# A change to a kernel

A Trainium2 kernel in raw Bass. Each change is traced through the code before it is run; then its result is given, and at the end why.

## The inputs

From the reference program:

~~~python
D_MODEL = 1024
BATCH = 1
SEQ = 512
DEPTH = 2
GRID_W = 64
CTX_LEN = 256
N_MIXERS = 4
MIX_DIFF, MIX_GMLP, MIX_NATTEN, MIX_FOURIER = 0, 1, 2, 3
CTX_READERS = (MIX_DIFF, MIX_NATTEN)
EPS = 1e-6
NEG_INF = -1e30
ROPE_BASE = 10000.0
DA_HEADS = 8
DA_HEAD_DIM = 64
DA_V_DIM = 2 * DA_HEAD_DIM
DA_WIDTH = DA_HEADS * DA_V_DIM
DA_Q_BLOCK = 128
GM_CHUNK = 128
GM_GROUPS = 8
GM_WIDTH = 2 * D_MODEL
GM_GROUP_DIM = GM_WIDTH // GM_GROUPS
NA_HEADS = 16
NA_HEAD_DIM = D_MODEL // NA_HEADS
NA_WIDTH = NA_HEADS * NA_HEAD_DIM
NA_WIN_R = 8
NA_WIN_C = 16
NA_COL_BLOCK = 16
NA_COL_BAND = 2 * NA_COL_BLOCK
FN_GROUPS = 4
N_EXPERTS = 16
EXPERT_DIM = D_MODEL
EC_CAPACITY_FACTOR = 2
kernel_name = 'hybrid_diffusion_trunk'
_drawn_inputs = setup_inputs
def setup_inputs(seed: int = 0) -> dict:
    key = jax.random.key(seed)
    keys = iter(jax.random.split(key, 40))
    def nrm(shape, scale):
        return jax.random.normal(next(keys), shape, jnp.float32) * scale
    def gain(shape):
        return 1.0 + nrm(shape, 0.02)
    n_a, n_b, n_c, n_d = [len(range(kind, DEPTH, N_MIXERS)) for kind in range(N_MIXERS)]
    d = D_MODEL
    return {
        'x': nrm((BATCH, SEQ, d), 1.0),
        'c': nrm((BATCH, d), 1.0),
        'ctx': nrm((BATCH, CTX_LEN, d), 1.0),
        'c_ctx': nrm((d,), 1.0),
        'ada_w': nrm((DEPTH, d, 6 * d), 0.5 * d ** -0.5),
        'ada_b': nrm((DEPTH, 6 * d), 0.01),
        'mixer_norm_g': gain((DEPTH, d)),
        'moe_norm_g': gain((DEPTH, d)),
        'router_w': nrm((DEPTH, d, N_EXPERTS), d ** -0.5),
        'moe_w_gate': nrm((DEPTH, N_EXPERTS, d, EXPERT_DIM), d ** -0.5),
        'moe_w_up': nrm((DEPTH, N_EXPERTS, d, EXPERT_DIM), d ** -0.5),
        'moe_w_down': nrm((DEPTH, N_EXPERTS, EXPERT_DIM, d), EXPERT_DIM ** -0.5),
        'da_w_in': nrm((n_a, d, 3 * DA_WIDTH), d ** -0.5),
        'da_lambda_q1': nrm((n_a, DA_HEAD_DIM), 0.1),
        'da_lambda_k1': nrm((n_a, DA_HEAD_DIM), 0.1),
        'da_lambda_q2': nrm((n_a, DA_HEAD_DIM), 0.1),
        'da_lambda_k2': nrm((n_a, DA_HEAD_DIM), 0.1),
        'da_subln_g': gain((n_a, DA_V_DIM)),
        'da_w_out': nrm((n_a, DA_WIDTH, d), DA_WIDTH ** -0.5),
        'gm_w_in': nrm((n_b, d, 2 * GM_WIDTH), d ** -0.5),
        'gm_v_g': gain((n_b, GM_WIDTH)),
        'gm_w_s': nrm((n_b, GM_GROUPS, GM_CHUNK, GM_CHUNK), GM_CHUNK ** -0.5),
        'gm_b_s': 1.0 + nrm((n_b, GM_GROUPS, GM_CHUNK), 0.02),
        'gm_w_out': nrm((n_b, GM_WIDTH, d), GM_WIDTH ** -0.5),
        'na_w_in': nrm((n_c, d, 3 * NA_WIDTH), d ** -0.5),
        'na_rpb': nrm((n_c, NA_HEADS, 2 * NA_WIN_R - 1, 2 * NA_WIN_C - 1), 0.1),
        'na_w_out': nrm((n_c, NA_WIDTH, d), NA_WIDTH ** -0.5),
        'fn_w_out': nrm((n_d, d, d), d ** -0.5),
        'final_norm_g': gain((d,)),
    }
def setup_inputs(seed=0):
    import zlib
    import numpy as np
    out = dict(_drawn_inputs(seed))
    spreads = {}
    factors = {'ada_b': 3.028,
     'mixer_norm_g': 6.823,
     'moe_norm_g': 6.159,
     'da_lambda_q1': 6.556,
     'da_lambda_k1': 8.0,
     'da_lambda_q2': 6.363,
     'da_lambda_k2': 8.0,
     'da_subln_g': 8.0,
     'gm_v_g': 8.0,
     'gm_b_s': 8.0,
     'final_norm_g': 2.719}
    for name, (base, spread) in spreads.items():
        noise = np.random.default_rng([zlib.crc32(name.encode()), seed]).standard_normal(out[name].shape)
        drawn = base * np.exp(spread * noise) if base else spread * noise
        out[name] = jnp.asarray(drawn.astype(out[name].dtype))
    for name, factor in factors.items():
        out[name] = (out[name] * factor).astype(out[name].dtype)
    return out
~~~

## The kernel

This version passes the check below. Parts that the changes do not touch are left out, as marked.

~~~python
from contextlib import ExitStack
import numpy as np
import concourse.bass as bass
from concourse import mybir
F32 = mybir.dt.float32
F32R = mybir.dt.float32r
BF16 = mybir.dt.bfloat16
I32 = mybir.dt.int32
ALU = mybir.AluOpType
ACT = mybir.ActivationFunctionType
AX = mybir.AxisListType
P = 128
D = 1024
DT = D // P
SEQ = 512
TT = SEQ // P
CTX = 256
CT = CTX // P
KEYS = CTX + SEQ
KT = KEYS // P
GRID_W = 64
EPS = 1e-6
HEADS = 8
HD = 64
# ... lines 25 to 28 left out
NE = 16
CAP = 64
KB = 1024
R_C, R_CC, R_MIX, R_MOE, R_FIN, R_SUB, R_VG, R_N = 0, 8, 16, 32, 48, 56, 57, 73
def rope_tables():
# ... lines 34 to 36 left out
    rows, cols = (t // GRID_W).astype(np.float32), (t % GRID_W).astype(np.float32)
# ... lines 38 to 44 left out
def shape_constants():
    cos, sin = rope_tables()
    ident = np.eye(P, dtype=np.float32)
# ... lines 48 to 51 left out
def build(nc, ctx, t, out):
    base = 16512
# ... lines 54 to 56 left out
    def small(name, shape, dt=F32):
        a = nc.alloc_sbuf_tensor_at(name, shape, dt, offset=base + cursor[0])
        size = int(np.prod(shape[1:])) * (2 if dt == BF16 else 4)
        cursor[0] += (size + 31) // 32 * 32
        assert cursor[0] <= 26 * KB
        return a
    def sem(name):
        return ctx.enter_context(nc.semaphore(name))
    XT = at("XT", 0, [P, DT, SEQ])
    ident = small("ident", [P, P])
# ... lines 67 to 70 left out
    ones_b = small("ones_b", [P, P], BF16)
    CT1 = small("CT1", [P, R_N])
    CT2 = small("CT2", [P, 96])
    silu_c = small("silu_c", [P, DT, 32])
    MOD = small("MOD", [P, 2, 48])
    MODC = small("MODC", [P, 16])
    coef = small("coef", [P, 5, DT])
    rw = small("rw", [P, 2, DT, NE])
    lam4 = at("lam4", 120, [P, 4, HD])
    shift_rw = small("shift_rw", [P, DT, NE])
    const_lg = small("const_lg", [P, NE])
    lam_s = small("lam_s", [P, 4])
    neg_lam = small("neg_lam", [P, 1])
    subg = small("subg", [P, 1])
# ... lines 85 to 90 stand in the diff
    row_ratio = small("row_ratio", [P, 2, 2])
    sum_all = small("sum_all", [P, HEADS * TT])
    AFF = small("AFF", [P, TT, NE])
    PM = small("PM", [P, TT, NE])
    MB = small("MB", [P, TT, NE], BF16)
    LG = small("LG", [P, TT, NE])
    st4 = small("st4", [P, 2, TT])
    aff_c = small("aff_c", [P, 2])
    M8 = small("M8", [NE, 8])
    vsq = small("vsq", [P, TT, 4])
    XR = at("XR", 58, [P, TT, D])
    CR = at("CR", 74, [P, CT, D])
    CXT = at("CXT", 82, [P, DT, CTX])
# ... lines 104 to 121 left out
    QF = at("QF", 58, [P, HEADS, SEQ])
    KF = at("KF", 74, [P, HEADS, KEYS])
    VF = at("VF", 98, [P, KT, D])
    COS = at("COS", 198, [P, SEQ])
    SIN = at("SIN", 200, [P, SEQ])
    QT = at("QT", 202, [P, KEYS])
# ... lines 128 to 133 left out
    AT = [at(f"AT{i}", 150 + 3 * i, [P, KT, P]) for i in range(2)]
    E = [at(f"E{i}", 162 + 6 * i, [P, 2, KEYS]) for i in range(4)]
    OSQ = [at(f"OSQ{i}", 156 + 0.5 * i, [P, P]) for i in range(2)]
    VB = [at(f"VB{i}", (46, 157)[i], [P, KT, P]) for i in range(2)]
    OF = at("OF", 26, [P, HEADS, SEQ])
    DGA = [at("DGA0", 42, [P, TT, P]), at("DGA1", 44, [P, TT, P])]
# ... lines 140 to 155 left out
    OH = at("OH", 178, [P, TT, P])
# ... lines 157 to 160 left out
    YS = at("YS", 188, [P, D])
    YH = at("YH", 192, [P, D], F32R)
    YL = at("YL", 196, [P, D], F32R)
# ... lines 164 to 183 left out
    FG = at("FG", 26, [P, DT, SEQ])
    FO = at("FO", 42, [P, TT, D])
    FSQ = at("FSQ", 58, [P, DT, SEQ])
    ROWF = at("ROWF", 74, [P, SEQ])
    bank = [ctx.enter_context(nc.psum_tensor(f"bank{i}", [P, 512], F32)) for i in range(2)]
    sc_a = ctx.enter_context(nc.psum_tensor("sc_a", [P, 1536], F32))
    sc_b = ctx.enter_context(nc.psum_tensor("sc_b", [P, 1536], F32))
    SCP = [sc_a, sc_b]
    PB = [bank[0][:, :], bank[1][:, :]] + [s[:, 512 * i:512 * i + 512] for s in SCP for i in range(3)]
# ... lines 193 to 209 left out
    s_dve = sem("vector_chain")
# ... lines 211 to 241 left out
        def link(self, ins):
            ins.then_inc(self.s, 1)
            self.n = self.n + 1
            self.eng.wait_ge(self.s, self.n)
    HEAD_PIECES = 16
    STEP = []
    for n, extra in enumerate((3, 3, 3, 3, 4, 0)):
        STEP.append(("w", n // 2, n % 2))
        done = sum(kind == "a" for kind, _, _ in STEP)
# ... lines 251 to 254 left out
        src = t[name] if len(t[name].shape) == 1 else t[name].rearrange("a n -> (a n)")
        rows = src.rearrange("(r p) -> r p", p=P)
# ... lines 257 to 285 left out
    def pe_spread(pe, done, dg, acc, n):
        for i in range(n):
            mm = nc.tensor.matmul(acc[:, i * P:(i + 1) * P], ones[:, :], dg[:, i, :], start=True, stop=True)
        mm.then_inc(done, 1)
    def rsqrt(ch, sums, n, scale):
        v, y, a = nv[:, 0:n], ny[:, 0:n], na[:, 0:n]
        ch.link(nc.vector.tensor_scalar(v, sums, scale, EPS, ALU.mult, ALU.add))
        ch.link(nc.vector.tensor_scalar(y.bitcast(I32), v.bitcast(I32), 1, None, ALU.logical_shift_right))
        ch.link(nc.vector.tensor_scalar(y.bitcast(I32), y.bitcast(I32), -1.0, float(0x5F3759DF), ALU.mult, ALU.add))
        for _ in range(3):
            ch.link(nc.vector.tensor_tensor(a, y, y, ALU.mult))
            ch.link(nc.vector.scalar_tensor_tensor(a, a, -0.5, v, ALU.mult, ALU.mult))
            ch.link(nc.vector.scalar_tensor_tensor(y, a, 1.5, y, ALU.add, ALU.mult))
    def diagonal(dg, n, done, first=0):
# ... lines 300 to 303 left out
    def act_squares(act, N, src, sq, tokens, ready=None):
# ... lines 305 to 334 left out
    def pe_ada(pe, piece, m, landed, bank_=PB[7]):
# ... lines 336 to 341 left out
    def pe_ada_columns(pe, n, bank_=PB[7]):
# ... lines 343 to 423 left out
        for dst, src in SMALL_LOADS:
# ... lines 425 to 467 left out
    def dve_modulation(dst, r, bias, bank_=PB[7]):
        src = bank_.rearrange("p (b g r) -> p g b r", b=4, g=4)[:, :, :, r]
# ... lines 470 to 473 left out
    def dve_head(dve, ch):
# ... lines 475 to 478 left out
        for n in range(12):
            dve.wait_ge(s_xtT, n + 1)
            dst = XT[:, n, :] if n < 8 else CXT[:, 2 * (n - 8):2 * (n - 8) + 2, :].rearrange("p a n -> p (a n)")
# ... lines 482 to 493 left out
        for N, src, u, b in ((nx, XT, U0, 0), (nc_, CXT, UC0, 3)):
# ... lines 495 to 505 left out
        for N, u, n, c0, B in ((nx, U0, 0, CTX, MOD[:, 0, :]), (nc_, UC0, 1, 0, MODC[:, :])):
            for d in range(DT + 1):
# ... lines 508 to 514 left out
                if d > 0:
                    dve.wait_ge(*N("hi", d))
                    nc.vector.tensor_tensor(H0l[:, d - 1, c], u[:, d - 1, :], H0h[:, d - 1, c], ALU.subtract).then_inc(
                        N["lo"], 1)
    def dve_projections(dve):
        with dve.Fori(0, 2) as body:
            for step in range(2):
                for r in range(4):
# ... lines 523 to 528 left out
                    if kind == 0:
                        dst = QF[:, head, :].rearrange("p a n -> p (a n)")
                    else:
                        dst = KF[:, head, CTX:].rearrange("p a n -> p (a n)")
                        nc.vector.tensor_scalar(KF[:, head, 0:CTX].rearrange("p a n -> p (a n)"), QT[:, 0:CTX], 1.0, None,
                                                ALU.mult)
                    nc.vector.tensor_tensor(dst, lat, COS[:, :], ALU.mult).then_inc(s_cos, 1)
# ... lines 536 to 538 left out
                    nc.vector.tensor_tensor(dst, dst, RT[:, :], ALU.add).then_inc(s_rope, 1)
                dve.wait_ge(s_pw, body * 12 + (step * 6 + 8))
                for i, b in enumerate((6, 0, 1)):
                    dst = VF[:, 2 * i:2 * i + 2, bass.ds(body * 512 + step * 256, 256)]
                    nc.vector.tensor_scalar(dst, PB[b].rearrange("p (a n) -> p a n", a=2), 1.0, None, ALU.mult).then_inc(
# ... lines 544 to 546 left out
                dst = MOD[:, bass.ds(body, 1), c:c + 16].rearrange("p a n -> p (a n)")
                dve_modulation(dst, 0, CT2[:, bass.ds(body * 48 + c, 16)]).then_inc(s_mod, 1)
# ... lines 549 to 558 left out
    def pool_projections(pool):
        def lo(body, k):
            pool.wait_ge(s_hi, body * 12 + (k + 1))
            nc.gpsimd.tensor_tensor(st0l[k % 2][:, :, :], raww[k % RW_][:, :, :], st0h[k % 2][:, :, :],
                                    ALU.subtract).then_inc(s_lo, 1)
# ... lines 564 to 588 left out
    s_pv = sem("tile_times_v_ready")
    s_osq = sem("tile_output_copied")
    s_sub = sem("tile_squares_summed")
    PROJ_ADA = HEAD_PIECES + 64
    PROJ_PW = 2 + 24
    PV0 = 256
    SUMS0 = 384
    SLOTS = HEADS * TT
    def over_heads(eng, slot):
# ... lines 598 to 600 left out
        with eng.Fori(1, HEADS // 2 - 1) as body:
# ... lines 602 to 604 left out
        for h in range(2):
            for qt in range(TT):
                slot(HEADS - 2, h, qt)
        for qt in range(TT):
            slot(HEADS, 0, qt)
    def due(base, h, qt, late):
        if not isinstance(base, int):
            return True
        s = (base + h) * TT + qt - late
# ... lines 614 to 619 stand in the diff
        pe.wait_ge(s_mod, 5)
# ... lines 621 to 626 stand in the diff
                    pe.wait_ge(s_qkl, base * 3 + (3 * h + 3))
                if due(base, h, qt, 2):
                    pe.wait_ge(s_exp, s - 1)
                S = SCP[qt % 2]
                q = slice(qt * P, qt * P + P)
# ... lines 632 to 637 left out
            if due(base, h, qt, 3):
                pe.wait_ge(s_at, s * 2 - 4)
            if due(base, h, qt, 4):
                pe.wait_ge(s_osq, s - 3)
            if due(base, h, qt, 2):
# ... lines 643 to 654 stand in the diff
                if qt == 3:
# ... lines 656 to 662 stand in the diff
    def act_attention(act):
        act.wait_ge(s_pw, PROJ_PW)
# ... lines 665 to 670 stand in the diff
                act.wait_ge(s_tra, s - 1)
                src = PB[0].rearrange("p (a n) -> p a n", a=4)
                nc.scalar.activation(AT[qt % 2][:, 0:4, :], src, ACT.Copy).then_inc(s_at, 1)
            if due(base, h, qt, 0):
                if due(base, h, qt, 4):
                    act.wait_ge(s_trb, s - 3)
                act.wait_ge(s_bias, s + 1)
                for j in range(2):
                    ins = nc.scalar.activation(E[qt][:, j, :], SCP[qt % 2][:, j * KEYS:(j + 1) * KEYS], ACT.Exp,
                                               bias=row_bias[:, qt % 2, j:j + 1], scale=HD ** -0.5,
                                               accum_out=row_sum[:, qt % 2, j:j + 1])
                ins.then_inc(s_exp, 1)
            if due(base, h, qt, 3):
                if due(base, h, qt, 5):
                    act.wait_ge(s_sub, s - 4)
# ... lines 686 to 698 stand in the diff
        k = KF[:, head, :].rearrange("p a n -> p (a n)")
        steps = ((Qh[b][0:HD, 0, :], q[0:HD, :]), (Qh[b][HD:P, 1, :], q[HD:P, :]), (Kh[b][:, :], k))
        for n in parts:
            nc.vector.tensor_scalar(*steps[n], 1.0, None, ALU.mult).then_inc(s_qkh, 1)
    def dve_attention(dve):
        dve.wait_ge(s_rope, 1 + 16)
        dve.wait_ge(s_pw, PROJ_PW)
        dve_split_hi(slice(0, 1), 0, range(3))
        for i in range(2):
            for q in (Qh, Ql):
                nc.vector.memset(q[i][HD:P, 0, :].bitcast(F32), 0.0)
                ins = nc.vector.memset(q[i][0:HD, 1, :].bitcast(F32), 0.0)
            ins.then_inc(s_zero, 1)
        def slot(base, h, qt):
# ... lines 713 to 715 left out
            if live:
# ... lines 717 to 720 left out
                dve.wait_ge(s_rat, s * 3 - 1 if begun(base, h, qt, 1) else 1)
                nc.vector.tensor_scalar(row_bias[:, par, :], row_max[:, :], -HD ** -0.5, None, ALU.mult).then_inc(
                    s_bias, 1)
            if due(base, h, qt, 1):
# ... lines 725 to 729 left out
                dst = sum_all[:, bass.ds(s - 1, 1)]
                nc.vector.tensor_scalar(dst, row_sum[:, par, 0:1], 1.0, None, ALU.mult)
                nc.vector.reciprocal(row_ratio[:, par, 0:1], row_sum[:, par, 1:2]).then_inc(s_rat, 1)
# ... lines 733 to 742 left out
    def pool_attention(pool):
# ... lines 744 to 746 left out
        def lo(head, count, b):
            q = QF[:, head, :].rearrange("p a n -> p (a n)")
            k = KF[:, head, :].rearrange("p a n -> p (a n)")
            for n, (dst, src, hi) in enumerate(((Ql[b][0:HD, 0, :], q[0:HD, :], Qh[b][0:HD, 0, :]),
                                                (Ql[b][HD:P, 1, :], q[HD:P, :], Qh[b][HD:P, 1, :]),
                                                (Kl[b][:, :], k, Kh[b][:, :]))):
                pool.wait_ge(s_qkh, count + (n + 1))
                if n > 0:
                    pool.wait_ge(s_qkl, count + n)
                nc.gpsimd.tensor_tensor(dst, src, hi, ALU.subtract).then_inc(s_qkl, 1)
            pool.wait_ge(s_qkl, count + 3)
        def v_of_head(b, columns, count):
            nc.gpsimd.tensor_copy(VB[b][:, :, :], VF[:, :, columns]).then_inc(s_vb, 1)
            pool.wait_ge(s_vb, count)
# ... lines 761 to 776 left out
    s_dga = sem("head_factors_on_diagonal")
    s_osp = sem("head_factors_spread")
    s_on = sem("head_output_normed")
# ... lines 780 to 782 left out
    def split_piece(act, n, src, hi, landed, used, done):
# ... lines 784 to 786 left out
        nc.scalar.activation(hi, src, ACT.Copy).then_inc(done, 1)
    def sp_out_projection(sp, pieces):
        for n in pieces:
            if n == 0:
                sp.wait_ge(s_ada, PROJ_ADA)
                sp.wait_ge(s_lo, RW_ + 24)
                sp.wait_ge(s_rope, 1 + 16)
            if n == 7:
# ... lines 795 to 809 stand in the diff
            if n == 4:
                pe.wait_ge(s_on, HEADS)
            for j in range(2):
                kt = 2 * kp + j
                if chunk == 0:
                    pe.wait_ge(s_ohl, kt + 1)
                for m in range(4):
                    w = slice(m * P, m * P + P)
                    mm = three(PB[4 * (1 - chunk) + m], stoh[n % 2][:, j, w], stol[n % 2][:, j, w], OHh[:, kt, :],
                               OHl[:, kt, :], kt == 0, kt == HEADS - 1)
# ... lines 820 to 826 stand in the diff
        act.wait_ge(s_sub, SLOTS)
        act.wait_ge(s_trb, SLOTS)
        def hi(n):
# ... lines 830 to 832 left out
        for h in range(HEADS):
            act.wait_ge(s_on, h + 1)
            nc.scalar.activation(OHh[:, h, :], OF[:, h, :], ACT.Copy).then_inc(s_ohh, 1)
# ... lines 836 to 839 left out
    def pool_out_projection(pool):
        for n in range(8):
            pool.wait_ge(s_ohi, n + 1)
# ... lines 843 to 869 stand in the diff
            dve.wait_ge(s_ohh, h + 1)
            nc.vector.tensor_tensor(OHl[:, h, :], OF[:, h, :], OHh[:, h, :], ALU.subtract).then_inc(s_ohl, 1)
        dve_router_weights(ch, 0)
        dve_add_to_stream(dve, s_opw, 0, 16, (4, 0), s_xo)
    def dve_add_to_stream(dve, used, layer, gate, banks, done):
        for d in range(DT):
# ... lines 876 to 878 left out
            nc.vector.scalar_tensor_tensor(XT[:, d, :], PB[banks[d // 4] + d % 4], g, XT[:, d, :], ALU.mult,
                                           ALU.add).then_inc(done, 1)
    PAIRS = NE // 2
    PIECES = 12
    class Signals:
        KINDS = dict(
            rwc=("router_weights_ready", 3), fac=("token_factors_ready", 1), soft=("router_softmax_chain", 3), aff=("affinities_ready", 1),
            afft=("affinities_turned", 1), wk=("affinities_by_expert", 1), mask=("chosen_ready", 1),
            maskt=("chosen_turned", 1), mb=("chosen_in_bf16", 1), rank=("ranks_summed", 1),
# ... lines 888 to 898 stand in the diff
        def __init__(self, layer):
            self.layer = layer
        def __getitem__(self, name):
            return self.landed if name == "land" else self.sems[name]
        def __call__(self, name, n, slot=None):
            if name == "land":
                return self.landed[slot], n + self.layer * (PAIRS * PIECES // WR * 16)
# ... lines 906 to 917 left out
    def sp_moe(sp, L, before):
        S = ME[L]
        def load(b, r):
            name = ("moe_w_gate", "moe_w_up", "moe_w_down")[r % 6 // 2]
            src = t[name][L, bass.ds(b * 4 + r // 6, 1), r % 2 * 512:r % 2 * 512 + 512, :]
            sp.dma_start(RING[L][r % WR][:, :, :], src.rearrange("e (a p) n -> p (e a) n", p=P)).then_inc(
# ... lines 924 to 950 left out
    def pe_moe_head(pe, L, N, added):
        S, F = ME[L], FREE[L]
# ... lines 953 to 960 left out
        small = PB[F[5]]
# ... lines 962 to 972 left out
        def tokens(n):
            i, half = n % TT, n // TT
# ... lines 975 to 1011 left out
    def pe_gather(S):
        for d in range(DT):
            for j in range(TT):
# ... lines 1015 to 1024 stand in the diff
                pe.wait_ge(*S("acc", i * DT + (d - DT - 1)))
            w = slice(d * P, d * P + P)
            nc.tensor.matmul(PB[6 + d % 2], YH[:, w], SM[:, :], start=True, stop=False)
            nc.tensor.matmul(PB[6 + d % 2], YL[:, w], SM[:, :], start=False, stop=True).then_inc(S["sc"], 1)
    def pe_moe(pe, L):
        S = ME[L]
        def pair(b, c, first, last):
            i = b * 2 + c
            for a in range(2):
                for m in range(3):
                    if m == 2:
                        if a == 0:
                            if not first:
# ... lines 1038 to 1054 left out
                        elif not last:
                            pe.wait_ge(*S("oh", i + 2))
                            pe.wait_ge(*S("xsa", i + 1))
                            pe.wait_ge(*S("xsb", i + 1))
                            pe_gather(S)
                        pe.wait_ge(*S("hid", i * 2 + (a + 1)))
                        for j in range(4):
                            mm = nc.tensor.transpose(PB[3][:, j * P:j * P + P], HID[:, j * P:j * P + P], ident[:, :])
                        mm.then_inc(S["hidm"], 1)
# ... lines 1064 to 1075 stand in the diff
                            for n in range(2):
                                k = half * 4 + j
                                if m < 2:
                                    x = XS[:, k, a * 64:a * 64 + 64]
                                else:
                                    x = HIDT[:, j, half * 64:half * 64 + 64]
# ... lines 1082 to 1086 left out
        pe_scatter(pe, S, PAIRS)
    def act_moe_head(act, L, N, added):
        S, F = ME[L], FREE[L]
        act_squares(act, N, XT, SQ, SEQ, (added, lambda d: d + 1))
        act.wait_ge(*S("parts", 1))
        nc.scalar.activation(LOGC[:, :], PB[F[1]], ACT.Copy).then_inc(S["pc1"], 1)
        def tokens(n):
            act.wait_ge(*S("hb", n + 1))
            i, half = n % TT, n // TT * 512
            nc.scalar.activation(XTM[:, i, half:half + 512], PB[F[BLOCK[n % 4]]], ACT.Copy,
                                 scale=ny[:, i:i + 1]).then_inc(S["tm"], 1)
# ... lines 1098 to 1102 left out
        nc.scalar.activation(WK[:, :], PB[F[6]][0:NE, :], ACT.Copy).then_inc(S["wk"], 1)
        for n in range(1, 2 * TT):
            tokens(n)
        act_gathered(act, L, 1)
        if L == 0:
            act.wait_ge(s_ada, PROJ_ADA + 16)
# ... lines 1109 to 1115 stand in the diff
        ins.then_inc(S["xsa"], 1)
    def act_moe(act, L):
        S = ME[L]
        def pair(b, c, first, last):
            i = b * 2 + c
            for a in range(2):
                act.wait_ge(*S("used", i * PIECES + (6 * a + 2)))
                if not first or a == 1:
                    act.wait_ge(*S("hid", i * 2 + a))
                nc.scalar.activation(SG[:, :], PB[0], ACT.Silu).then_inc(S["sg"], 1)
                if a == 0:
                    act.wait_ge(*S("smt", i + 1))
                    nc.scalar.activation(SM[:, :], PB[3], ACT.Copy).then_inc(S["sm"], 1)
                    act.wait_ge(*S("afm", i + 1))
                    if not first:
                        act.wait_ge(*S("ys", i * 4))
                    for e in range(2):
                        column = PB[6][:, bass.ds(i * 2 + (e * NE + e), 1)]
                        ins = nc.scalar.activation(aff_c[:, e:e + 1], column, ACT.Copy)
                    ins.then_inc(S["afc"], 1)
                elif not last:
                    act_gathered(act, L, i + 2)
                act.wait_ge(*S("hidm", i * 2 + (a + 1)))
                nc.scalar.activation(HIDT[:, :, :], PB[3].rearrange("p (a n) -> p a n", a=4), ACT.Copy).then_inc(
                    S["hidt"], 1)
                act.wait_ge(*S("used", i * PIECES + (6 * a + 6)))
# ... lines 1142 to 1156 stand in the diff
            for a in range(2):
                ins = nc.vector.tensor_scalar(OH[:, j, a * CAP:a * CAP + CAP], slots[:, :], PM[:, j, e(a)], None,
                                              ALU.is_equal)
        ins.then_inc(S["oh"], 1)
    def dve_router_weights(ch, L):
        S = ME[L]
        n = 2 + 2 * L
        dve_coef(ch, n, MOD[:, L, 32:40], CT1[:, R_MOE + 8 * L:R_MOE + 8 * L + 8])
        for d in range(DT):
            ins = nc.vector.tensor_scalar(shift_rw[:, d, :], rw[:, L, d, :], MOD[:, L, 24 + d:25 + d], None, ALU.mult)
        ins.then_inc(S["rwc"], 1)
        nc.vector.memset(rw_pad[:, :, NE:32], 0.0)
        for d in range(DT):
            ins = nc.vector.tensor_scalar(rw_pad[:, d, 0:NE], rw[:, L, d, :], coef[:, n, d:d + 1], None, ALU.mult)
        ins.then_inc(S["rwc"], 1)
# ... lines 1172 to 1174 left out
    def dve_moe_head(dve, ch, L, N, added):
        S, F = ME[L], FREE[L]
# ... lines 1177 to 1182 left out
        for i in range(TT):
            lg = sums[:, i * NE:i * NE + NE]
            ins = nc.vector.scalar_tensor_tensor(LG[:, i, :], lg, ny[:, i:i + 1], const_lg[:, :], ALU.mult, ALU.add)
# ... lines 1186 to 1188 left out
        for i in range(TT):
            ins = nc.vector.tensor_scalar(LG[:, i, :], LG[:, i, :], st4[:, 0, i:i + 1], None, ALU.subtract)
        ins.then_inc(S["soft"], 1)
        nc.vector.tensor_copy(na[:, 0:TT], ny[:, 0:TT]).then_inc(S["fac"], 1)
# ... lines 1193 to 1195 left out
        for i in range(TT):
            ins = nc.vector.tensor_scalar(AFF[:, i, :], LG[:, i, :], st4[:, 0, i:i + 1], None, ALU.mult)
        ins.then_inc(S["aff"], 1)
        dve.wait_ge(*S("wk", 1))
        for n in range(CAP // 8):
            ch.link(nc.vector.max(M8[:, :], WK[:, :]))
            ch.link(nc.vector.match_replace(WK[:, :], M8[:, :], WK[:, :], -1.0))
# ... lines 1203 to 1208 left out
        ch.link(nc.vector.tensor_tensor(PM[:, :, :], PB[F[5]][:, 0:TT * NE].rearrange("p (a n) -> p a n", a=TT),
                                        MB[:, :, :], ALU.mult))
        dve_one_hots(S, lambda a: slice(a, a + 1))
        dve_gathered(dve, L, 1)
        if L == 0:
            dve.wait_ge(s_adt, 6)
# ... lines 1215 to 1221 stand in the diff
        ins.then_inc(S["xsb"], 1)
    def dve_moe(dve, L):
        S = ME[L]
# ... lines 1225 to 1231 stand in the diff
        def pair(b, c, first, last):
            i = b * 2 + c
            for a in range(2):
                dve.wait_ge(*S("sg", i * 2 + (a + 1)))
                dve.wait_ge(*S("used", i * PIECES + (6 * a + 4)))
                if not first or a == 1:
                    dve.wait_ge(*S("hidm", i * 2 + a))
                nc.vector.tensor_tensor(HID[:, :], PB[1], SG[:, :], ALU.mult).then_inc(S["hid"], 1)
                if a == 0 and not first:
                    add(i)
                if a == 0 and not last:
                    dve.wait_ge(*S("afm", i + 1))
# ... lines 1244 to 1253 stand in the diff
    O_PIECES = D // 512 * (GW // P // 2)
    s_gland = [sem(f"gmlp_w_landed_{i}") for i in range(RAWG)]
    s_ghi = sem("gmlp_w_hi_ready")
# ... lines 1257 to 1270 left out
    def sp_gmlp(sp):
        sp.wait_ge(*ME[0]("used", PAIRS * PIECES))
# ... lines 1273 to 1275 left out
        sp.wait_ge(*ME[0]("sc", PAIRS * DT))
        sp.wait_ge(*ME[0]("yl", PAIRS))
        for n in range(V_PIECES + U_PIECES + O_PIECES):
            if n >= RAWG:
                sp.wait_ge(s_glo, n - RAWG + 1)
            if n < V_PIECES + U_PIECES:
                c = GW + n // 4 * 512 if n < V_PIECES else (n - V_PIECES) // 4 * 512
                src = t["gm_w_in"][0, n % 4 * 256:n % 4 * 256 + 256, c:c + 512]
            else:
                m = n - V_PIECES - U_PIECES
                src = t["gm_w_out"][0, m % 8 * 256:m % 8 * 256 + 256, m // 8 * 512:m // 8 * 512 + 512]
            sp.dma_start(rawg[n % RAWG][:, :, :], src.rearrange("(a p) n -> p a n", p=P)).then_inc(
                s_gland[n % RAWG], 16)
    def pool_gmlp(pool):
        for n in range(V_PIECES + U_PIECES + O_PIECES):
            pool.wait_ge(s_ghi, n + 1)
            nc.gpsimd.tensor_tensor(stgl[n % 2][:, :, :], rawg[n % RAWG][:, :, :], stgh[n % 2][:, :, :],
                                    ALU.subtract).then_inc(s_glo, 1)
    def pe_gmlp(pe):
# ... lines 1295 to 1302 left out
        with pe.Fori(0, 2) as body:
            for c in range(2):
                if c == 1:
                    pe.wait_ge(s_wc, 2)
                for n in range(4):
                    pe.wait_ge(s_glo, body * 8 + (c * 4 + n + 1))
                    for j in range(2):
                        kt = 2 * n + j
                        pe.wait_ge(*ng("lo", kt + 1))
# ... lines 1312 to 1318 left out
        for c in range(4):
            for n in range(4):
                pe.wait_ge(s_glo, V_PIECES + c * 4 + n + 1)
                for j in range(2):
                    kt = 2 * n + j
# ... lines 1324 to 1345 left out
        for n in range(O_PIECES):
            chunk, kp = n // 8, n % 8
            pe.wait_ge(s_glo, V_PIECES + U_PIECES + n + 1)
            for j in range(2):
                kt = 2 * kp + j
                if chunk == 0:
                    pe.wait_ge(s_gl, kt + 1)
# ... lines 1353 to 1362 left out
    def act_gmlp(act):
# ... lines 1364 to 1373 left out
        for i in range(2):
            src = PB[5 + i].rearrange("p (a n) -> p a n", a=4)
            nc.scalar.activation(WST[:, 4 * i:4 * i + 4, :], src, ACT.Copy).then_inc(s_wc, 1)
        def v_tile(c, i):
# ... lines 1378 to 1380 left out
            src = PB[4 * (c % 2) + i].rearrange("p (a n) -> p a n", a=4)
            nc.scalar.activation(v, src, ACT.Gelu_apprx_tanh).then_inc(s_gel, 1)
# ... lines 1383 to 1400 left out
    def dve_gmlp(dve, ch):
# ... lines 1402 to 1406 left out
        dve.wait_ge(*ng("spread", 1))
        dve.wait_ge(*ME[0]("acc", PAIRS * DT))
        for d in range(DT + 1):
# ... lines 1410 to 1412 left out
            if d > 0:
                dve.wait_ge(*ng("hi", d))
                nc.vector.scalar_tensor_tensor(H1l[:, d - 1, :], U1[:, d - 1, :], MOD[:, 1, d - 1:d],
                                               H1h[:, d - 1, :], ALU.add, ALU.subtract).then_inc(ng["lo"], 1)
# ... lines 1417 to 1422 left out
        for f in range(GW // P):
# ... lines 1424 to 1427 left out
            for i in range(TT):
                tok = slice(i * P, i * P + P)
                ins = nc.vector.scalar_tensor_tensor(buf[:, tok], PB[4 + f % 4][:, tok], CT1[:, R_VG + f:R_VG + f + 1],
                                                     BSB[:, f // 2, :], ALU.mult, ALU.add)
            ins.then_inc(s_gt, 1)
# ... lines 1433 to 1438 left out
            nc.vector.tensor_tensor(GL[:, f, :], buf[:, :], GH[:, f, :], ALU.subtract).then_inc(s_gl, 1)
        dve_router_weights(ch, 1)
        for d in range(DT):
            if d % 4 == 0:
# ... lines 1443 to 1449 stand in the diff
    s_fo2 = sem("final_first_halves_ready")
# ... lines 1451 to 1463 stand in the diff
        dve_copy_sums(dve, nf, PB[0], ROWF)
        dve.wait_ge(*nf("sums", 1))
        rsqrt(ch, PB[1][:, 0:TT], TT, 1.0 / D)
# ... lines 1467 to 1484 stand in the diff
            sp.wait_ge(s_fo, i + 1)
            sp.wait_ge(s_fo2, i + 1)
            sp.dma_start(out[0, i * P:i * P + P, :], FO[:, i, :]).then_inc(s_out, 16)
        sp.wait_ge(s_out, TT * 16)
    def before_experts_0(sp):
        def before(r):
            if r == 0:
                sp.wait_ge(s_qkl, 3 * HEADS)
                sp.wait_ge(s_vb, HEADS)
            elif r == 4:
                sp_out_projection(sp, (7,))
                sp.wait_ge(s_ohl, HEADS)
            elif r == 5:
                sp.wait_ge(s_osp, HEADS)
# ... lines 1499 to 1549 left out
        ch = Chain(dve, s_dve)
# ... lines 1551 to 1588 left out
~~~

## The check

Each version is built for the chip and then run in the instruction-level simulator with its race detector on. The run must end, and the outputs must be finite and agree with the reference within bounds. A version can fail by a data race, a semaphore race, a deadlock, NaN or inf, wrong values, a read of memory that it has not written, or a refusal by the build. The simulator fills memory that was never written with NaN and refuses most reads of bytes that still belong to an earlier tile.

## Change 1, to the kernel above

~~~diff
--- before.py
+++ after.py
@@ -85,6 +85,8 @@
     nv = small("nv", [P, HEADS * TT])
     ny = small("ny", [P, HEADS * TT])
     na = small("na", [P, HEADS * TT])
+    fv = small("fv", [P, HEADS * TT])
+    head_f = small("head_f", [P, HEADS * TT])
     row_max = small("row_max", [P, 2])
     row_bias = small("row_bias", [P, 2, 2])
     row_sum = small("row_sum", [P, 2, 2])
@@ -614,6 +616,8 @@
         return 0 <= s < SLOTS
     def begun(base, h, qt, late):
         return not isinstance(base, int) or (base + h) * TT + qt >= late
+    def rest_bank(base):
+        return PB[3] if isinstance(base, int) and base == HEADS else PB[1]
     def pe_attention(pe):
         pe.wait_ge(s_evv, 3 + 12)
         pe.wait_ge(s_evk, 2 + 4 * 2)
@@ -621,6 +625,10 @@
         pe.wait_ge(s_zero, 1)
         def slot(base, h, qt):
             s = base * TT + (TT * h + qt)
+            rest = rest_bank(base)
+            if qt == 2 and isinstance(base, int) and base == HEADS:
+                pe_spread_head(pe, 0)
+                pe_spread_head(pe, 1)
             if due(base, h, qt, 0):
                 if qt == 0:
                     pe.wait_ge(s_qkh, base * 3 + (3 * h + 3))
@@ -643,12 +651,12 @@
                 pe.wait_ge(s_comb, s - 1)
                 src = E[(qt - 2) % 4]
                 for kt in range(KT):
-                    mm = nc.tensor.transpose(PB[kt // 4][:, kt % 4 * P:kt % 4 * P + P], src[:, 0, kt * P:kt * P + P],
+                    mm = nc.tensor.transpose((PB[0], rest)[kt // 4][:, kt % 4 * P:kt % 4 * P + P], src[:, 0, kt * P:kt * P + P],
                                              ident[:, :])
                     if kt in (3, 5):
                         mm.then_inc((s_tra, s_trb)[kt // 4], 1)
             if due(base, h, qt, 4):
-                dst = PB[1][:, bass.ds(s + (SUMS0 - 4), 1)]
+                dst = rest[:, bass.ds(s + (SUMS0 - 4), 1)]
                 nc.tensor.matmul(dst, OSQ[qt % 2][:, :], ones[:, 0:1], start=True, stop=True,
                                  skip_group_check=True).then_inc(s_sub, 1)
             if due(base, h, qt, 3):
@@ -656,7 +664,7 @@
                     pe.wait_ge(s_vb, base + (h + 1))
                 v = VB[h] if qt == 3 else VB[1 - h]
                 for kt in range(KT):
-                    mm = nc.tensor.matmul(PB[1][:, PV0:PV0 + P], v[:, kt, :], AT[(qt - 3) % 2][:, kt, :],
+                    mm = nc.tensor.matmul(rest[:, PV0:PV0 + P], v[:, kt, :], AT[(qt - 3) % 2][:, kt, :],
                                           start=(kt == 0), stop=(kt == KT - 1), skip_group_check=True)
                 mm.then_inc(s_pv, 1)
         over_heads(pe, slot)
@@ -665,6 +673,7 @@
         act.wait_ge(s_ada, PROJ_ADA)
         def slot(base, h, qt):
             s = base * TT + (TT * h + qt)
+            rest = rest_bank(base)
             if due(base, h, qt, 2):
                 if due(base, h, qt, 5):
                     act.wait_ge(s_pv, s - 4)
@@ -686,13 +695,13 @@
                 act.wait_ge(s_pv, s - 2)
             if due(base, h, qt, 2):
                 act.wait_ge(s_trb, s - 1)
-                src = PB[1][:, 0:2 * P].rearrange("p (a n) -> p a n", a=2)
+                src = rest[:, 0:2 * P].rearrange("p (a n) -> p a n", a=2)
                 nc.scalar.activation(AT[qt % 2][:, 4:6, :], src, ACT.Copy).then_inc(s_at, 1)
             if due(base, h, qt, 3):
-                nc.scalar.activation(OSQ[(qt - 3) % 2][:, :], PB[1][:, PV0:PV0 + P], ACT.Square)
+                nc.scalar.activation(OSQ[(qt - 3) % 2][:, :], rest[:, PV0:PV0 + P], ACT.Square)
                 q = (qt - 3) % TT
                 dst = OF[:, bass.ds(base + (h - (qt < 3)), 1), q * P:q * P + P].rearrange("p a n -> p (a n)")
-                nc.scalar.activation(dst, PB[1][:, PV0:PV0 + P], ACT.Copy).then_inc(s_osq, 1)
+                nc.scalar.activation(dst, rest[:, PV0:PV0 + P], ACT.Copy).then_inc(s_osq, 1)
         over_heads(act, slot)
     def dve_split_hi(head, b, parts):
         q = QF[:, head, :].rearrange("p a n -> p (a n)")
@@ -795,15 +804,14 @@
                 sp.wait_ge(s_olo, 3)
             src = t["da_w_out"][0, n % 4 * 256:n % 4 * 256 + 256, n // 4 * 512:n // 4 * 512 + 512]
             sp.dma_start(rawo[n][:, :, :], src.rearrange("(a p) n -> p a n", p=P)).then_inc(s_oland[n], 16)
+    SPREAD = (PB[2], PB[1])
+    def pe_spread_head(pe, h):
+        pe.wait_ge(s_dga, h + 1)
+        if h >= 2:
+            pe.wait_ge(s_on, h - 1)
+        pe_spread(pe, s_osp, DGA[h % 2], SPREAD[h % 2], TT)
     def pe_out_projection(pe):
-        def spread(h):
-            pe.wait_ge(s_dga, h + 1)
-            if h >= 2:
-                pe.wait_ge(s_on, h - 1)
-            pe_spread(pe, s_osp, DGA[h % 2], PB[2 + h % 2], TT)
         pe.wait_ge(s_exp, SLOTS)
-        spread(0)
-        spread(1)
         for n in range(8):
             chunk, kp = n // 4, n % 4
             pe.wait_ge(s_olo, n + 1)
@@ -820,7 +828,7 @@
                 if chunk == 0 and kt + 2 < HEADS:
                     if j == 1:
                         mm.then_inc(s_opw, 1)
-                    spread(kt + 2)
+                    pe_spread_head(pe, kt + 2)
                 elif j == 1:
                     mm.then_inc(s_opw, 1)
     def act_out_projection(act):
@@ -843,27 +851,32 @@
             nc.gpsimd.tensor_tensor(stol[n % 2][:, :, :], rawo[n][:, :, :], stoh[n % 2][:, :, :],
                                     ALU.subtract).then_inc(s_olo, 1)
     def dve_out_projection(dve, ch):
-        n = SLOTS
         dve.wait_ge(s_comb, SLOTS)
-        ch.link(nc.vector.reciprocal(sum_all[:, :], sum_all[:, :]))
-        dve.wait_ge(s_sub, SLOTS)
-        ch.link(nc.vector.tensor_tensor(nv[:, :], PB[1][:, SUMS0:SUMS0 + n], sum_all[:, :], ALU.mult))
-        ch.link(nc.vector.tensor_tensor(nv[:, :], nv[:, :], sum_all[:, :], ALU.mult))
-        rsqrt(ch, nv[:, :], n, 1.0 / P)
-        ch.link(nc.vector.tensor_tensor(ny[:, :], ny[:, :], sum_all[:, :], ALU.mult))
+        def factors(a, b, bank_):
+            c = sum_all[:, a:b]
+            dve.wait_ge(s_sub, b)
+            ch.link(nc.vector.reciprocal(c, c))
+            ch.link(nc.vector.tensor_tensor(fv[:, 0:b - a], bank_[:, SUMS0 + a:SUMS0 + b], c, ALU.mult))
+            ch.link(nc.vector.tensor_tensor(fv[:, 0:b - a], fv[:, 0:b - a], c, ALU.mult))
+            rsqrt(ch, fv[:, 0:b - a], b - a, 1.0 / P)
+            ch.link(nc.vector.tensor_tensor(head_f[:, a:b], ny[:, 0:b - a], c, ALU.mult))
+        done = SLOTS - 4
+        factors(0, done, PB[1])
         def diag(h):
             if h >= 2:
                 dve.wait_ge(s_osp, h - 1)
             for i in range(TT):
-                ins = nc.vector.tensor_scalar(DGA[h % 2][:, i, :], ident[:, :], ny[:, TT * h + i:TT * h + i + 1], None,
+                ins = nc.vector.tensor_scalar(DGA[h % 2][:, i, :], ident[:, :], head_f[:, TT * h + i:TT * h + i + 1], None,
                                               ALU.mult)
             ins.then_inc(s_dga, 1)
         diag(0)
         diag(1)
-        dve.wait_ge(s_osq, SLOTS)
         for h in range(HEADS):
+            dve.wait_ge(s_osq, TT * (h + 1))
+            if h == 4:
+                factors(done, SLOTS, PB[3])
             dve.wait_ge(s_osp, h + 1)
-            nc.vector.scalar_tensor_tensor(OF[:, h, :], OF[:, h, :], subg[:, :], PB[2 + h % 2], ALU.mult,
+            nc.vector.scalar_tensor_tensor(OF[:, h, :], OF[:, h, :], subg[:, :], SPREAD[h % 2], ALU.mult,
                                            ALU.mult).then_inc(s_on, 1)
             if h + 2 < HEADS:
                 diag(h + 2)
@@ -888,11 +901,11 @@
             hb=("token_blocks_turned", 2 * TT), tm=("token_blocks_ready", 2 * TT), parts=("row_parts_summed", 1),
             pc0=("square_sums_copied", 1), pc1=("logit_parts_copied", 1), oh=("one_hots_ready", PAIRS),
             smt=("one_hots_turned", PAIRS), sm=("one_hots_by_slot_ready", PAIRS), afm=("slot_affinities_summed", PAIRS),
-            afc=("slot_affinities_ready", PAIRS), gath=("tokens_gathered", PAIRS),
+            afc=("slot_affinities_ready", PAIRS), gath=("half_of_tokens_features_gathered", 2 * PAIRS),
             xsa=("gathered_first_half_copied", PAIRS), xsb=("gathered_second_half_copied", PAIRS),
             used=("expert_piece_used", PAIRS * PIECES), sg=("silu_ready", NE), hid=("hidden_ready", NE),
             hidm=("hidden_turned", NE), hidt=("hidden_by_feature_ready", NE), ys=("outputs_scaled", 2 * NE),
-            yh=("outputs_hi_ready", PAIRS), yl=("outputs_lo_ready", PAIRS), sc=("outputs_scattered", PAIRS * DT),
+            yh=("outputs_hi_ready", 2 * PAIRS), yl=("outputs_lo_ready", 2 * PAIRS), sc=("outputs_scattered", PAIRS * DT),
             acc=("outputs_added", PAIRS * DT))
         sems = {k: sem(name) for k, (name, _) in KINDS.items()}
         landed = [sem(f"ring_landed_{i}") for i in range(WR)]
@@ -1015,10 +1028,12 @@
                 mm = nc.tensor.matmul(PB[4 + d // 4][:, d % 4 * P:d % 4 * P + P], XTM[:, j, d * P:d * P + P],
                                       OH[:, j, :], start=(d % 4 == 0 and j == 0), stop=(j == TT - 1),
                                       skip_group_check=True)
-        mm.then_inc(S["gath"], 1)
+            if d % 4 == 3:
+                mm.then_inc(S["gath"], 1)
     def pe_scatter(pe, S, i):
-        pe.wait_ge(*S("yl", i))
         for d in range(DT):
+            if d % 4 == 0:
+                pe.wait_ge(*S("yl", i * 2 - (d == 0)))
             if d == 0:
                 pe.wait_ge(*S("afc", i))
             if d >= 2:
@@ -1064,12 +1079,11 @@
                         pe.wait_ge(*S("hidt", i * 2 + (a + 1)))
                         if a == 1 or not first:
                             pe.wait_ge(*S("ys", i * 4 + (2 * a)))
-                    elif m == 0 and a == 0:
-                        pe.wait_ge(*S("xsa", i + 1))
-                        pe.wait_ge(*S("xsb", i + 1))
-                    elif m == 0:
+                    elif m == 0 and a == 1:
                         pe.wait_ge(*S("hid", i * 2 + 1))
                     for half in range(2):
+                        if m == 0 and a == 0:
+                            pe.wait_ge(*S(("xsa", "xsb")[half], i + 1))
                         r = c * PIECES + a * 6 + m * 2 + half
                         pe.wait_ge(*S("land", b * (TURN // WR * 16) + (r // WR + 1) * 16, r % WR))
                         for j in range(4):
@@ -1109,7 +1123,7 @@
             nc.scalar.activation(ADS[:, :], PB[F[7]], ACT.Copy).then_inc(s_ads, 1)
     def act_gathered(act, L, count):
         S = ME[L]
-        act.wait_ge(*S("gath", count))
+        act.wait_ge(*S("gath", count * 2 - 1))
         for d in range(4):
             ins = nc.scalar.activation(XS[:, d, :], PB[4][:, d * P:d * P + P], ACT.Identity,
                                        bias=MOD[:, L, 24 + d:25 + d], scale=coef[:, 2 + 2 * L, d:d + 1])
@@ -1142,15 +1156,16 @@
                 if a == 0:
                     act.wait_ge(*S("afc", i + 1))
                     if not first:
-                        act.wait_ge(*S("yl", i))
+                        act.wait_ge(*S("yl", i * 2))
                 for half in range(2):
-                    rows = slice(half * 64, half * 64 + 64)
-                    nc.scalar.activation(YS[a * 64:a * 64 + 64, half * 512:half * 512 + 512], PB[2][rows, :], ACT.Copy,
+                    rows, cols = slice(half * 64, half * 64 + 64), slice(half * 512, half * 512 + 512)
+                    nc.scalar.activation(YS[a * 64:a * 64 + 64, cols], PB[2][rows, :], ACT.Copy,
                                          scale=aff_c[rows, a:a + 1]).then_inc(S["ys"], 1)
-            act.wait_ge(*S("ys", i * 4 + 4))
-            if not first:
-                act.wait_ge(*S("sc", i * DT))
-            nc.scalar.activation(YH[:, :], YS[:, :], ACT.Copy).then_inc(S["yh"], 1)
+                    if a == 1:
+                        act.wait_ge(*S("ys", i * 4 + (3 + half)))
+                        if not first:
+                            act.wait_ge(*S("sc", i * DT))
+                        nc.scalar.activation(YH[:, cols], YS[:, cols], ACT.Copy).then_inc(S["yh"], 1)
         over_pairs(act, pair)
     def dve_one_hots(S, e):
         for j in range(TT):
@@ -1215,7 +1230,7 @@
             dve_modulation(MOD[:, 1, 0:16], 0, CT2[:, 48:64], PB[F[7]]).then_inc(s_mod, 1)
     def dve_gathered(dve, L, count):
         S = ME[L]
-        dve.wait_ge(*S("gath", count))
+        dve.wait_ge(*S("gath", count * 2))
         for d in range(4, DT):
             ins = nc.vector.tensor_scalar(XS[:, d, :], PB[5][:, (d - 4) * P:(d - 3) * P], coef[:, 2 + 2 * L, d:d + 1],
                                           MOD[:, L, 24 + d:25 + d], ALU.mult, ALU.add)
@@ -1225,7 +1240,7 @@
         def add(i):
             for d in range(DT):
                 if d == 0 and not (isinstance(i, int) and i == 1):
-                    dve.wait_ge(*S("yl", i))
+                    dve.wait_ge(*S("yl", i * 2))
                 dve.wait_ge(*S("sc", i * DT + (d - DT + 1)))
                 nc.vector.scalar_tensor_tensor(XT[:, d, :], PB[6 + d % 2], MOD[:, L, 40 + d:41 + d], XT[:, d, :],
                                                ALU.mult, ALU.add).then_inc(S["acc"], 1)
@@ -1244,10 +1259,12 @@
                     dve_one_hots(S, lambda a: bass.ds(i * 2 + (2 + a), 1))
             if not last:
                 dve_gathered(dve, L, i + 2)
-            dve.wait_ge(*S("yh", i + 1))
-            if not first:
-                dve.wait_ge(*S("sc", i * DT))
-            nc.vector.tensor_tensor(YL[:, :], YS[:, :], YH[:, :], ALU.subtract).then_inc(S["yl"], 1)
+            for half in range(2):
+                cols = slice(half * 512, half * 512 + 512)
+                dve.wait_ge(*S("yh", i * 2 + (1 + half)))
+                if not first:
+                    dve.wait_ge(*S("sc", i * DT))
+                nc.vector.tensor_tensor(YL[:, cols], YS[:, cols], YH[:, cols], ALU.subtract).then_inc(S["yl"], 1)
         over_pairs(dve, pair)
         add(PAIRS)
     V_PIECES = U_PIECES = GW // 512 * (DT // 2)
@@ -1443,7 +1460,8 @@
                 dve.wait_ge(s_gused, V_PIECES + U_PIECES + 8 * (d // 4 + 1))
             nc.vector.scalar_tensor_tensor(XT[:, d, :], PB[d], MOD[:, 1, 16 + d:17 + d], XT[:, d, :], ALU.mult,
                                            ALU.add).then_inc(s_xg, 1)
-    s_fg = sem("stream_times_gain_ready")
+    s_fg = sem("stream_times_gain_first_half_ready")
+    s_fga = sem("stream_times_gain_second_half_ready")
     s_fny = sem("final_factors_ready")
     s_ft = sem("final_blocks_turned")
     s_fo = sem("final_second_halves_ready")
@@ -1451,13 +1469,16 @@
     s_out = sem("output_written")
     def act_final(act):
         act_squares(act, nf, XT, FSQ, SEQ, (ME[0]["acc"], lambda d: (2 * PAIRS - 1) * DT + d + 1))
+        for d in range(4, DT):
+            nc.scalar.activation(FG[:, d, :], XT[:, d, :], ACT.Copy, scale=CT1[:, R_FIN + d:R_FIN + d + 1]).then_inc(
+                s_fga, 1)
         act.wait_ge(s_fny, 1)
         for n in range(1, 2 * TT, 2):
             act.wait_ge(s_ft, n + 1)
-            nc.scalar.activation(FO[:, n // 2, 512:1024], PB[n], ACT.Copy, scale=ny[:, n // 2:n // 2 + 1]).then_inc(
+            nc.scalar.activation(FO[:, n // 2, 512:1024], PB[(n + 2) % 8], ACT.Copy, scale=ny[:, n // 2:n // 2 + 1]).then_inc(
                 s_fo, 1)
     def dve_final(dve, ch):
-        for d in range(DT):
+        for d in range(4):
             dve.wait_ge(*ME[1]("acc", (PAIRS - 1) * DT + d + 1))
             nc.vector.tensor_scalar(FG[:, d, :], XT[:, d, :], CT1[:, R_FIN + d:R_FIN + d + 1], None, ALU.mult).then_inc(
                 s_fg, 1)
@@ -1467,18 +1488,20 @@
         nc.vector.tensor_copy(st4[:, 0, :], ny[:, 0:TT]).then_inc(s_fny, 1)
         for n in range(0, 2 * TT, 2):
             dve.wait_ge(s_ft, n + 1)
-            nc.vector.tensor_scalar(FO[:, n // 2, 0:512], PB[n], ny[:, n // 2:n // 2 + 1], None, ALU.mult).then_inc(
+            nc.vector.tensor_scalar(FO[:, n // 2, 0:512], PB[(n + 2) % 8], ny[:, n // 2:n // 2 + 1], None, ALU.mult).then_inc(
                 s_fo2, 1)
     def pe_final(pe):
         pe_sums(pe, nf, FSQ, PB[0])
         pe_sums_by_token(pe, nf, ROWF, PB[1])
-        pe.wait_ge(s_fg, DT)
+        pe.wait_ge(s_fg, 4)
         for n in range(2 * TT):
             if n == 1:
+                pe.wait_ge(s_fga, 4)
+            if n == 6:
                 pe.wait_ge(s_fny, 1)
             for j in range(4):
-                mm = nc.tensor.transpose(PB[n][:, j * P:j * P + P], FG[:, n % 2 * 4 + j, n // 2 * P:n // 2 * P + P],
-                                         ident[:, :])
+                mm = nc.tensor.transpose(PB[(n + 2) % 8][:, j * P:j * P + P],
+                                         FG[:, n % 2 * 4 + j, n // 2 * P:n // 2 * P + P], ident[:, :])
             mm.then_inc(s_ft, 1)
     def sp_final(sp):
         for i in range(TT):
~~~

### Trace

**Step 1. Inventory.**
- Small buffers: `fv`, `head_f`, 128 bytes each.
- Attention (PE, ACT): tail slots with `base == HEADS` use `PB[3]` instead of `PB[1]` for transposes 4-5, P·V and sums. PE issues head spreads 0 and 1 at tail `qt == 2`.
- Out projection: spreads go to `(PB[2], PB[1])`. DVE factors are split into 0:28 from `PB[1]` and 28:32 from `PB[3]`. The `s_osq` wait becomes per head.
- MoE: `gath`, `yh`, `yl` count two per pair. The waits on `xsa`/`xsb`, `gath`, `yh`, `yl` change.
- Final: `FG` 4-7 moves to ACT under `s_fga`. Blocks go to `PB[(n + 2) % 8]`, and the `s_fny` wait moves to `n == 6`.

**Step 2. Space.** The visible small tensors come to about 6.75 KB with the new 256 bytes. Five names are left out, and so is the cursor's start. If it starts at 16 KB, where `XT` ends, room is left under `assert cursor[0] <= 26 * KB`. Printed lines show no overflow.

**Step 3. Is `PB[3]` free at tail qt 0 (s = 32)?** `PB[3]` is `sc_a[:, 512:1024]`, last holding scores of slot 30. PE waits `s_comb >= 31`, and combining slot 30 needs its exps, which ACT ran out of `sc_a`. Slot 31 uses `sc_b`. The bank is free.

**Step 4. Do columns and counts match?** Sum of slot s-4 goes to column `s + 380`. For s = 31 that is 411 in `PB[1]` (slot 27); for s = 32..35 it is 412..415 in `PB[3]`. `factors(0, 28, PB[1])` reads 384:412 and `factors(28, 32, PB[3])` reads 412:416. `start=True` in P·V clears written-bits, not data, as the Trainium skill's PSUM page states, so earlier sums survive. ACT takes the same `rest` for each late value.

**Step 5. Does PE at tail qt 2 deadlock?** It waits `s_dga >= 2`. DVE needs `s_comb` 32 and `s_sub` 28. The sum of slot 27 was issued at s = 31, and `diag(0)`, `diag(1)` have no further wait. No cycle. Spread 1 overwrites `PB[1]`: ACT's reads there end with osq 29, which PE awaited at s = 32 (`s_osq, s - 3`), and DVE's read precedes `s_dga`. Spread 0 in `PB[2]` lies over consumed scores.

**Step 6. What else uses bank `PB[1]` when DVE reads it at `s_sub >= 28`?** In PE slot 31 the order is sum 27 (increment to 28), then P·V of slot 28 into `PB[1][:, 256:384]`. ACT in slot 31 runs exp 31, waits `s_pv` 29, then reads `PB[1]` for AT of slot 29 and for OSQ/OF of slot 28. DVE also waits `s_comb` 32, which needs exp 31, but that exp precedes ACT's `PB[1]` reads. Printed waits do not order DVE's read after those ACT reads. Bytes are disjoint (384:412 against 0:384), yet the bank is shared, and the skill's PSUM page says two readers of one bank and quadrant collide too. By duration: after exp, ACT needs one 256-column copy and two 128-column passes, around 1 µs. DVE must copy the sum, take a reciprocal, combine 768 fp32 columns, then run a linked reciprocal before its first `PB[1]` read, which lands later. P·V 28 should have finished before exp 31 ends. The overlap looks unlikely in time but remains unproved; the combine's own waits are left out.

**Step 7. Factor lifetimes.** `rsqrt` rewrites `nv`, `ny`, `na`; `diag` now reads `head_f`, so the second call at h = 4 disturbs nothing. `diag(6)` made at h = 4 reads 24:28, and `diag(7)` at h = 5 reads 28:32 after it was linked. Head h waits `s_osq >= 4(h + 1)`, exactly slots 0..4h+3 of `OF`. Chunk 0 uses `PB[4..7]`; chunk 1 touches `PB[0..3]` only after `s_on` 8. Each new product has at most one PSUM input, which is legal. Other tenants of the DGA bytes are not all printed.

**Step 8. Gather.** Increments fall at d = 3 and 7. For pair 0 ACT waits 1 and DVE 2; for pair 1, 3 and 4; for pair 7, 15 and 16. The total 16 agrees with `2 * PAIRS`. ACT reads `PB[4]` while PE fills `PB[5]`, separate banks. Earlier readers of `XS` precede the gather on PE. Gate half 0 uses `XS[0:4]` after `xsa`, half 1 the rest after `xsb`.

**Step 9. YS/YH/YL.** Pair 0: YS increments 1, 2 (a = 0), then 3 and YH left, 4 and YH right. YH left waits for ys 3, which covers both row halves of columns 0:512. DVE waits yh 1, 2; PE scatter 1 waits yl 1 at d = 0 and 2 at d = 4. Pair 7: yh 15, 16, yl 15, 16. Overwriting YS waits yl `i * 2`; YH and YL wait sc `i * 8`. PE's scatter of the earlier pair was issued before, so no cycle.

**Step 10. Is the unchanged `ME[0]("yl", PAIRS)` in `sp_gmlp` stale?** It now means 8 of 16. The line before it waits sc 64, and the last scatter's d = 4 waited yl 16. The weakened wait is covered.

**Step 11. Final.** `pe_sums` over FSQ needs squares of all `XT`, hence acc complete, so `PB[6]`, `PB[7]` are free for n = 4, 5. n = 6, 7 take `PB[0]`, `PB[1]` after `s_fny`, which follows their readers. n = 1 waits `s_fga` 4 before reading `FG[4..7]`. Readers use the same index: ACT 3, 5, 7, 1; DVE 2, 4, 6, 0.

**Step 12. Weighing.** Counts, data lifetimes and waits agree across all hunks. The riskiest new access is DVE's `bank_[:, SUMS0 + a:SUMS0 + b]` on `PB[1]`. Its bytes are closed by `dve.wait_ge(s_sub, b)`; its bank is protected only by timing after `s_comb`. The forecast is a pass, with a bank race as the main alternative.

Verdict before the run: it passes the check (chance of passing: 66 in 100).

### Result

The version failed with a data race.

~~~text
PsumBankConflict: PSUM bank conflict (core 0): DVE READ(bank1) and the earlier PE WRITE(bank1) both use PSUM bank 1, partitions 0-31, and nothing orders them: the earlier instruction is PE instruction #2176 and engine DVE is only synchronized with PE instructions through #2170.
Prior Instruction I-2927 :  PE Matmult out=[dt.float32@bank1_set+256:[[512, 128], [1, 128]]] in=[dt.float32@AT0_134_set+640:[[768, 128], [1, 128]], dt.float32@VB1_143_set+640:[[768, 128], [1, 128]]] start_tensor_calc=False stop_tensor_calc=True tile_size=(128, 128) tile_position=(0, 0)  update:S[tile_times_v_ready]++1
Current Instruction I-9987 : DVE TensorTensor wait:S[vector_chain]>=18 out=[dt.float32@fv_72_set:[[32, 128], [1, 28]]] in=[dt.float32@bank1_set+384:[[512, 128], [1, 28]], dt.float32@sum_all_78_set:[[32, 128], [1, 28]]] op=AluOpType.mult  update:S[vector_chain]++1
~~~

## Trying a fix

Step 6 found this: DVE's fv product reads bank1+384, and PE #2176 is the last P·V matmul of slot 28, issued after the sum at #2170. `s_sub` cannot cover it. The repair must wait for `s_osq` 29, which ends both that write and ACT's reads.

~~~diff
--- before.py
+++ after.py
@@ -862,4 +862,5 @@
             ch.link(nc.vector.tensor_tensor(head_f[:, a:b], ny[:, 0:b - a], c, ALU.mult))
         done = SLOTS - 4
+        dve.wait_ge(s_osq, done + 1)
         factors(0, done, PB[1])
         def diag(h):
~~~

ACT raises `s_osq` to 29 in slot 31, after its wait for `s_pv` 29 and its last `PB[1]` reads; slots 32 onward use `PB[3]`. That increment needs nothing from `s_dga`, so PE's later wait makes no cycle. The `PB[3]` factors follow the last sum, with no P·V behind it. No count or space changes. The remaining risk is a second fault hidden in the MoE or final hunks. Chance of passing: 86 in 100.

The patched version passed the check.

The run confirms that one added wait removes the reported conflict; the patched version was not run on a chip. The patch cures the fault and gives up only the overlap of the first factors with the end of slot 28.

The statements "`s_sub` cannot cover it" and "The repair must wait for `s_osq` 29" are too strong: the first holds for a count of 28 only. PE issues sum 28 in slot 32, after P·V 28 and its wait for `s_osq` 29, so `s_sub` 29 would do, somewhat later.

## Why change 1 failed

The rule of the check is per PSUM bank: a DVE read and a PE write in one bank and quadrant need an order even where their columns are disjoint. Of its own engine's work, an increment orders only what came before it, so P·V work issued behind a sum is not covered by that sum's count.

Before the change, `dve.wait_ge(s_sub, SLOTS)` protected the read. The last sum follows every P·V in PE's queue.

The Trainium skill's PSUM page says a TensorE write and a VectorE access overlapping in one bank and quadrant raise `PSUM_COLLISION`, and reads return wrong data. On a chip the read could return wrong values whenever the two overlap; how often they would was not measured.

The trace in hindsight. Step 6 stood at the right place. It put P·V 28 after the increment to 28, then dismissed it: "P·V 28 should have finished before exp 31 ends." No printed wait makes exp 31 follow P·V 28, and a duration is not an order. It also dwelt on ACT's reads, while the message names the PE write. The patched version's wait orders both.

Step 12 called the bank "protected only by timing" and still forecast a pass, though the check includes a race detector. The removed line `dve.wait_ge(s_sub, SLOTS)` showed the loss: before sum 31 PE also awaited `s_osq` 32, so the old read followed ACT's reads as well. No step listed what that wait had ordered besides the sums.

Step 2's total holds with a KB of 1,000 bytes: the visible `small` tensors, new ones included, add to 6,752 bytes, which is about 6.6 of the code's `KB` of 1024.

To carry over. When a wait for the last of a series is cut to an earlier count so that part of a PSUM bank can be read sooner, list what the producing engine issues into that bank after the new count and what any other engine still does there. Require an order through semaphores, direct or through a chain of waits, and not a duration, between the read and each access of another engine to the same bank and quadrant.
